# A change to a kernel

A Trainium2 kernel in Tile for eight cores. Each change is traced through the code before it is run; then its result is given, and at the end why.

## The inputs

From the reference program:

~~~python
D_MODEL = 2048
BATCH = 1
SEQ = 512
DEPTH = 1
N_META = 16
CONV_K = 4
GDN_HEADS = 8
GDN_DK = 128
GDN_DV = 128
GDN_CHUNK = 64
GLA_HEADS = 4
GLA_DK = 128
GLA_DV = 256
GLA_CHUNK = 16
GLA_GATE_RANK = 16
GLA_GATE_NORMALIZER = 16.0
GDN_QK = GDN_HEADS * GDN_DK
GDN_V = GDN_HEADS * GDN_DV
GLA_QK = GLA_HEADS * GLA_DK
GLA_V = GLA_HEADS * GLA_DV
MIX_WIDTH = GDN_V + GLA_V
D_FF = -(-8 * D_MODEL // (3 * 256)) * 256
IN_SPLITS = (2 * GDN_QK + GDN_V, GDN_V, GDN_HEADS, GDN_HEADS, GLA_QK, GLA_QK, GLA_V, GLA_V, GLA_GATE_RANK)
D_IN = sum(IN_SPLITS)
IN_OFFSETS = tuple(int(i) for i in np.cumsum(IN_SPLITS)[:-1])
NORM_EPS = 1e-6
kernel_name = "hybrid_gdn_gla_meta_block"
_first_inputs = setup_float32
_narrow_inputs = setup_float32
~~~

The reference program's inputs, by name, type and shape, before any split over the cores:

~~~text
x: bfloat16 [1, 512, 2048]
meta_tokens: bfloat16 [16, 2048]
attn_norm_w: bfloat16 [1, 2048]
w_in: bfloat16 [1, 2048, 7200]
gdn_conv_w: bfloat16 [1, 4, 3072]
gdn_a_log: bfloat16 [1, 8]
gdn_dt_bias: bfloat16 [1, 8]
gdn_norm_w: bfloat16 [1, 128]
gla_gate_w2: bfloat16 [1, 16, 512]
gla_gate_b: bfloat16 [1, 512]
gla_norm_w: bfloat16 [1, 256]
w_out: bfloat16 [1, 2048, 2048]
ffn_norm_w: bfloat16 [1, 2048]
w_gate: bfloat16 [1, 2048, 5632]
w_up: bfloat16 [1, 2048, 5632]
w_down: bfloat16 [1, 5632, 2048]
final_norm_w: bfloat16 [2048]
~~~

## The kernel

This version passes the check below. Parts that the changes do not touch are left out, as marked.

~~~python
from concourse import mybir
import concourse.bass as bass
F32, BF, U16 = mybir.dt.float32, mybir.dt.bfloat16, mybir.dt.uint16
ALU = mybir.AluOpType
AF = mybir.ActivationFunctionType
ALL = ("core_a", "core_b", "hbm")
QUAD = ("core_a", "core_b")
GROUPS = [list(range(8))]
def input_shard_spec():
    return {
        "gdn_a_log": (None, ALL),
        "gdn_dt_bias": (None, ALL),
        "gla_gate_w2": (None, None, QUAD),
        "gla_gate_b": (None, QUAD),
        "ffn_norm_w": (None, ALL),
        "final_norm_w": (ALL,),
# ... lines 17 to 23 stand in the diff
    V, A, P, T = nc.vector, nc.scalar, nc.gpsimd, nc.tensor
    EPS = 1e-6
    pid = nc.partition_id()
    lh = pid // 2
    hf = pid % 2
    HALF = [(0, 272), (272, 256)]
    CH = [[0, 1, 2], [3, 4]]
    import contextlib
# ... lines 32 to 48 stand in the diff
        def pj(shape, dt=F32):
            return pt(shape, "pj", dt)
        def pl(shape, dt=F32):
            return pt(shape, "pl", dt)
        act = A.activation
        def rsqrt(dst, src, scale, ln, post=None):
            act(ln, src, AF.Ln, scale=scale, bias=eps_t[0 : src.shape[0]])
            if post is None:
                act(dst, ln, AF.Exp, scale=-0.5)
            else:
                act(dst, ln, AF.Exp, scale=-0.5, bias=post)
        def sigmoid(x, n):
            c = tmp([128, n], BF, "sc")
            V.tensor_scalar_max(c[:], x, -40.0)
            e = tmp([128, n], F32, "se")
            act(e[:], c[:], AF.Exp, scale=-1.0)
            act(e[:], e[:], AF.Ln, bias=1.0)
# ... lines 66 to 73 stand in the diff
        w2 = sb([17, 128], BF, "w2")
        w_s = sb([128, 16, 32], BF, "w_s")
        xin = ins["x"][0].rearrange("(t p) d -> p t d", p=128)
        w_in = ins["w_in"][0].rearrange("(k p) c -> p k c", p=128)
        S = nc.sync
# ... lines 79 to 85 stand in the diff
        A.dma_start(out=rows[12:13], in_=ins["gdn_norm_w"][:, :])
        A.dma_start(out=rows[13:14], in_=ins["gla_norm_w"][:, bass.ds(hf * 128, 128)])
        A.dma_start(out=rows[14:16], in_=ins["ffn_norm_w"][0].rearrange("(k p) -> k p", p=128))
        def load_w(name, off, width=128):
            t = sb([128, 16, width], BF, name)
            S.dma_start(out=t[:], in_=w_in[:, :, off])
            return t
        w_k = load_w("w_k", bass.ds(pid * 128 + 1024, 128))
        w_q = load_w("w_q", bass.ds(pid * 128, 128))
        w_v = load_w("w_v", bass.ds(pid * 128 + 2048, 128))
        S.dma_start(out=w_s[:, :, 0:16], in_=w_in[:, :, 7184:7200])
        S.dma_start(out=w_s[:, :, 16:32], in_=w_in[:, :, 4096:4112])
        S.dma_start(out=sc2[:, 0:1], in_=ins["gdn_a_log"][0:1, 0:1].broadcast_to([128, 1]))
        S.dma_start(out=sc2[:, 1:2], in_=ins["gdn_dt_bias"][0:1, 0:1].broadcast_to([128, 1]))
        S.dma_start(out=x_sb[2][:], in_=xin[:, 2])
        S.dma_start(out=x_sb[3][:], in_=xin[:, 3])
        w_z = load_w("w_z", bass.ds(pid * 128 + 3072, 128))
        S.dma_start(out=w2[0:16], in_=ins["gla_gate_w2"][0])
        S.dma_start(out=w2[16:17], in_=ins["gla_gate_b"][:, :])
        w_gk = load_w("w_gk", bass.ds(lh * 128 + 4624, 128))
        w_gq = load_w("w_gq", bass.ds(lh * 128 + 4112, 128))
        w_gv = sb([128, 16, 2, 128], BF, "w_gv")
        S.dma_start(out=w_gv[:, :, 0], in_=w_in[:, :, bass.ds(pid * 128 + 5136, 128)])
        S.dma_start(out=w_gv[:, :, 1], in_=w_in[:, :, bass.ds(lh * 256 + (1 - hf) * 128 + 5136, 128)])
        w_gr = load_w("w_gr", bass.ds(pid * 128 + 6160, 128))
        x_own = sb([128, 4, 256], BF, "x_own")
        S.dma_start(out=x_own[:], in_=xin[:, :, bass.ds(pid * 256, 256)])
        fw = sb([128, 256], BF, "fw")
        S.dma_start(out=fw[:], in_=ins["final_norm_w"][:].unsqueeze(0).broadcast_to([128, 256]))
# ... lines 115 to 198 stand in the diff
        V.tensor_copy(vecA[:], pr[:])
        vec = sb([128, 16], F32, "vec")
        diag = sb([128, 12, 128], BF, "diag")
        def row_consts():
            pr = pl([128, 16], BF)
            T.transpose(pr[:], rows[:], ident[0:16, 0:16])
            V.tensor_copy(vec[:], pr[:])
            for i in range(12):
                V.tensor_scalar_mul(diag[:, i], ident[:], vec[:, i : i + 1])
        nea = sb([128, 1], F32, "nea")
# ... lines 209 to 256 stand in the diff
        gq = sb([128, 528], BF, "gq")
        gk = sb([128, 528], BF, "gk")
        zs = sb([128, 512], BF, "zs")
        rs_ = sb([128, 512], BF, "rs_")
        s32 = sb([32, 640], F32, "s32")
        P.memset(s32[:], 0.0)
        lrT = sb([17, 640], BF, "lrT")
        P.memset(lrT[:], 1.0)
        v_gla = sb([128, 6, 256], BF, "v_gla")
# ... lines 266 to 268 left out
        for t in (qT, kT, vT):
            P.memset(t[:, 16:128], 0.0)
        MAINC = [(16, 256), (272, 256)]
        def proj(w, c0, n):
            p = pj([128, n])
            for kt in range(16):
                T.matmul(p[:], lhsT=w[:, kt], rhs=xT[:, kt, c0 : c0 + n], start=(kt == 0), stop=(kt == 15))
# ... lines 276 to 280 left out
        def proj_small(h):
            c0, n = HALF[h]
            p = pj([32, n])
            for kt in range(16):
                T.matmul(p[:], lhsT=w_s[:, kt], rhs=xT[:, kt, c0 : c0 + n], start=(kt == 0), stop=(kt == 15))
            for (a, b), dst in padded(s32, h):
                V.tensor_mul(dst, p[:, a:b], rb[0:32, c0 + a : c0 + b])
            for (_, src), (_, dst) in zip(padded(s32, h), padded(lrT, h)):
                V.tensor_copy(dst[0:16], src[0:16])
        silu = {}
        def proj_conv(i, h):
            c0, n = HALF[h]
            w = (w_q, w_k, w_v)[i]
            p = proj(w, c0, n)
            V.tensor_mul(raw[i][:, 3 + c0 : 3 + c0 + n], p[:], rb[:, c0 : c0 + n])
            pc = pl([128, n])
            for k in range(4):
                T.matmul(pc[:], lhsT=diag[:, 4 * i + k], rhs=raw[i][:, c0 + k : c0 + k + n], start=(k == 0), stop=(k == 3))
            sg = sigmoid(pc[:], n)
            if i == 2:
                for (a, b), dst in padded(vT, h):
                    V.tensor_mul(dst, sg[:, a:b], pc[:, a:b])
            else:
                s = tmp([128, n], BF, f"silu{i}{h}")
                V.tensor_mul(s[:], sg[:], pc[:])
                silu[i, h] = s
        def l2norm(i, h):
            c0, n = HALF[h]
            dstt = (qT, kT)[i]
            s = silu[i, h]
            sq = tmp([128, n], BF, "l2sq")
            V.tensor_mul(sq[:], s[:], s[:])
            pn = pl([128, n])
            T.matmul(pn[:], lhsT=ones_b[:], rhs=sq[:], start=True, stop=True)
            ln = tmp([128, n], F32, "l2ln")
            ex = tmp([128, n], BF, "l2ex")
            rsqrt(ex[:], pn[:], 1.0, ln[:], lq_t[:] if i == 0 else None)
            for (a, b), dst in padded(dstt, h):
                V.tensor_mul(dst, s[:, a:b], ex[:, a:b])
        def proj_gqk(h):
            c0, n = HALF[h]
            m0, mn = MAINC[h]
            p = proj(w_gk, c0, n)
            V.tensor_mul(gk[:, c0 : c0 + n], p[:], rb[:, c0 : c0 + n])
            p = proj(w_gq, m0, mn)
            V.scalar_tensor_tensor(out=gq[:, m0 : m0 + mn], in0=p[:], scalar=128.0**-0.5, in1=rb[:, m0 : m0 + mn], op0=ALU.mult, op1=ALU.mult)
        def proj_gv(h):
            for c in CH[h]:
                m = 16 if c == 0 else 128
                cs = 0 if c == 0 else 16 + 128 * (c - 1)
# ... lines 331 to 337 stand in the diff
            x = tmp([128, mn], BF, "xr")
            V.tensor_mul(x[:], p[:], rb[:, m0 : m0 + mn])
            sg = sigmoid(x[:], mn)
            V.scalar_tensor_tensor(out=dst[:, 256 * h : 256 * h + 256], in0=sg[:], scalar=vec[:, col : col + 1], in1=x[:], op0=ALU.mult, op1=ALU.mult)
# ... lines 342 to 347 left out
        mx = [sb([128, 2, 256], BF, f"mx{h}") for h in range(2)]
        def c3(t, n):
            return t.unsqueeze(1).broadcast_to([128, n, 128])
        st = [None, None]
        def gdn_intra(h):
            def at(shape, dt=F32):
                return pt(shape, f"g{h}", dt)
            def tm(shape, dt, tag):
                return tmp(shape, dt, tag + str(h))
            chs = CH[h]
            n = len(chs)
            main = [i for i, c in enumerate(chs) if c > 0]
            pab = at([128, n, 32])
            for i, c in enumerate(chs):
                T.transpose(pab[:, i], s32[:, 128 * c : 128 * c + 128], ident_f[0:32, 0:32])
            sm = tm([128, 8, n], F32, "sm")
            y, m_, sp, g, beta, nbeta = (sm[:, j] for j in range(6))
            vm = vmask[:, 0:n] if h == 0 else vmask[:, 1:3]
            ab = tm([128, n, 2], F32, "absel")
# ... lines 367 to 370 left out
            act(sp, m_, AF.Exp)
            act(sp, sp, AF.Ln, bias=1.0)
            V.scalar_tensor_tensor(out=sp, in0=y, scalar=0.0, in1=sp, op0=ALU.max, op1=ALU.add)
            V.scalar_tensor_tensor(out=g, in0=sp, scalar=nea[:], in1=vm, op0=ALU.mult, op1=ALU.mult)
            act(beta, ab[:, :, 1], AF.Exp, scale=-1.0)
            V.tensor_scalar_add(beta, beta, 1.0)
# ... lines 377 to 404 stand in the diff
            cs = 128 * chs[0]
            V.tensor_mul(qd[:].rearrange("p a b -> p (a b)"), qT[:, cs : cs + 128 * n], eg[:].rearrange("p a b -> p (a b)"))
            pk = at([128, n, 128], BF)
            for i, c in enumerate(chs):
                T.transpose(pk[:, i], kT[:, 128 * c : 128 * c + 128], ident[:])
            kbg, kd, vb = (tm([128, n, 128], BF, nm) for nm in ("kbg", "kd", "vb"))
            for i in range(n):
                act(kbg[:, i], pk[:, i], AF.Copy, scale=beg[:, i : i + 1])
            V.tensor_mul(kd[:], pk[:], ec[:, 1].unsqueeze(2).broadcast_to([128, n, 128]))
            pv = at([128, n, 128], BF)
            for i, c in enumerate(chs):
                T.transpose(pv[:, i], vT[:, 128 * c : 128 * c + 128], ident[:])
            for i in range(n):
                act(vb[:, i], pv[:, i], AF.Copy, scale=beta[:, i : i + 1])
            pkk = at([128, n, 128])
            for i, c in enumerate(chs):
# ... lines 421 to 428 left out
            QKT = tm([128, n, 128], BF, "QKT")
# ... lines 430 to 464 left out
            for s_ in (8, 16, 32, 64):
# ... lines 466 to 473 left out
                TT = tm([128, n, 128], BF, "TTm")
# ... lines 475 to 479 left out
        def gdn_scan(h):
            def at(shape, dt=F32):
                return pt(shape, f"g{h}", dt)
            chs = CH[h]
            TT, vb, nw, qd, QKT, kd, ec = st[h]
            po = at([128, 256])
            mi = 0
            for i, c in enumerate(chs):
                pu = at([128, 128])
                T.matmul(pu[:], lhsT=TT[:, i], rhs=vb[:, i], start=True, stop=False)
                T.matmul(pu[:], lhsT=nw[:, i], rhs=S_b[:], start=False, stop=True)
                vn = tmp([128, 128], BF, f"vn{h}")
                V.tensor_copy(vn[:], pu[:])
                if c > 0:
                    T.matmul(po[:, 128 * mi : 128 * mi + 128], lhsT=S_b[:], rhs=qd[:, i], start=True, stop=False)
                    T.matmul(po[:, 128 * mi : 128 * mi + 128], lhsT=vn[:], rhs=QKT[:, i], start=False, stop=True)
                    mi += 1
                pS = at([128, 128])
                T.matmul(pS[:], lhsT=kd[:, i], rhs=vn[:], start=True, stop=True)
                V.scalar_tensor_tensor(out=S_b[:], in0=S_f[:], scalar=ec[:, 2, i : i + 1], in1=pS[:], op0=ALU.mult, op1=ALU.add)
                V.scalar_tensor_tensor(out=S_f[:], in0=S_f[:], scalar=ec[:, 2, i : i + 1], in1=pS[:], op0=ALU.mult, op1=ALU.add)
            o_norm([po[:]], 128.0, zs[:, 256 * h : 256 * h + 256], mx[h][:, 0], at)
        def o_norm(parts, width, gate, dst, at):
            pn = at([128, 256])
            for j, p in enumerate(parts):
                sq = tmp([128, 256], BF, "osq")
                act(sq[:], p, AF.Square)
                T.matmul(pn[:], lhsT=ones_b[:], rhs=sq[:], start=(j == 0), stop=(j == len(parts) - 1))
            ln = tmp([128, 256], F32, "oln")
            rr = tmp([128, 256], BF, "orr")
            rsqrt(rr[:], pn[:], 1.0 / width, ln[:])
            t = tmp([128, 256], BF, "ot")
            V.tensor_mul(t[:], rr[:], gate)
# ... lines 513 to 519 stand in the diff
            nch = len(chs)
            py = at([128, nch, 128])
            for i, c in enumerate(chs):
                T.matmul(py[:, i], lhsT=lrT[:, 128 * c : 128 * c + 128], rhs=w2[:], start=True, stop=True)
            ab = tmp([128, nch, 128], F32, "gab")
            ng = tmp([128, nch, 128], F32, "gng")
            V.tensor_scalar_min(ng[:], py[:], 0.0)
            V.scalar_tensor_tensor(out=ab[:], in0=ng[:], scalar=2.0, in1=py[:], op0=ALU.mult, op1=ALU.subtract)
            act(ab[:], ab[:], AF.Exp)
            act(ab[:], ab[:], AF.Ln, bias=1.0)
            V.tensor_sub(la_t[:, chs[0] : chs[0] + nch], ng[:], ab[:])
            if h == 0:
                pe = at([128, 16])
                T.matmul(pe[:], lhsT=la_t[0:16, 0], rhs=Mc[0:16, 8, 0:16], start=True, stop=True)
                E = tmp([128, 16], F32, "Em")
                act(E[:], pe[:], AF.Exp, scale=1.0 / 16)
                km = tmp([128, 16], BF, "km")
                V.tensor_mul(km[:], E[:], gk[:, 0:16])
                pk = at([16, 128], BF)
                T.transpose(pk[:], km[:], ident[:])
                kmt = tmp([16, 128], BF, "kmt")
                A.copy(kmt[:], pk[:])
                p = at([128, 256])
                T.matmul(p[:], lhsT=kmt[:], rhs=v_gla[0:16, 0], start=True, stop=True)
                V.tensor_copy(SG_f[:], p[:])
                A.copy(SG_b[:], p[:])
            mains = [c for c in chs if c > 0]
            q, k = gq[:, m0 : m0 + 256], gk[:, m0 : m0 + 256]
            q2, k2 = (t.rearrange("p (c t) -> p c t", c=2) for t in (q, k))
            def expo(l0, nl):
                p = at([128, nl, 2, 128])
                for i, c in enumerate(mains):
                    T.matmul(p[:, :, i], lhsT=la_t[:, c], rhs=Mc[:, l0 : l0 + nl], start=True, stop=True)
                return p
            pe = expo(7, 2)
            E2 = tmp([128, 2, 2, 128], BF, "gE2")
# ... lines 556 to 569 stand in the diff
                T.matmul(p[:, i], lhsT=k2[:, i], rhs=q2[:, i], start=True, stop=True)
# ... lines 571 to 579 stand in the diff
                        return t.rearrange("p c (b t h) -> p (c b) t h", t=2, h=hh)
# ... lines 581 to 590 stand in the diff
                for d in range(2):
                    o = pod[:, d, 128 * i : 128 * i + 128]
                    T.matmul(o, lhsT=SG_b[:, 128 * d : 128 * d + 128], rhs=qg[:, i], start=True, stop=False)
                    T.matmul(o, lhsT=v_gla[:, c, 128 * d : 128 * d + 128], rhs=sc[:, i], start=False, stop=True)
                p = at([128, 256])
                T.matmul(p[:], lhsT=kdt[:, i], rhs=v_gla[:, c], start=True, stop=True)
                V.scalar_tensor_tensor(out=SG_b[:], in0=SG_f[:], scalar=eg[:, i : i + 1], in1=p[:], op0=ALU.mult, op1=ALU.add)
                V.scalar_tensor_tensor(out=SG_f[:], in0=SG_f[:], scalar=eg[:, i : i + 1], in1=p[:], op0=ALU.mult, op1=ALU.add)
            o_norm(po, 256.0, rs_[:, 256 * h : 256 * h + 256], mx[h][:, 1], at)
        def exchange(dst, src, stream, **kw):
            with tc.collective(replica_groups=GROUPS, shared_outs=[dst], sems=1, stream=stream) as cc:
                (recv,) = cc.sems
                inc = cc.remote_dma_broadcast_einops(dst, src, remote_sem=recv, **kw)
                cc.wait_inc(recv, inc, acquire=[dst])
        def allgather(dst, src, stream):
            exchange(dst, src, stream, repeat="R p f -> S p R f")
        def alltoall(dst, src, stream):
            exchange(dst, src, stream, rearrange="R p S f -> S p R f")
        xoT = sb([128, 2, 512], BF, "xoT", "xm")
        def own_x():
            for j in range(2):
                p = pj([128, 512], BF)
                for t in range(4):
                    T.transpose(p[:, 128 * t : 128 * t + 128], x_own[:, t, 128 * j : 128 * j + 128], ident[:])
                V.tensor_copy(xoT[:, j], p[:])
        def split2(dst, n, s):
            m = s.shape[1]
            V.tensor_copy(dst[:, n : n + m], s)
# ... lines 619 to 697 stand in the diff
            allgather(G3[c], pay2[c][:], f"fin{c}")
            V.tensor_reduce(out=s[:], in_=G3[c][:, :, 256:258], axis=mybir.AxisListType.XY, op=ALU.add)
            rsqrt(r[:], s[:], 1.0 / 2048, ln[:])
# ... lines 701 to 742 stand in the diff
        rb2a = sb([128, 2, 256], F32, "rb2a", "rb")
# ... lines 744 to 749 stand in the diff
        outproj(1)
# ... lines 751 to 764 stand in the diff
~~~

## The check

Each version is built for the chip and then run in the instruction-level simulator with its race detector on. The run must end, and the outputs must be finite and agree with the reference within bounds. A version can fail by a data race, a semaphore race, a deadlock, NaN or inf, wrong values, a read of memory that it has not written, or a refusal by the build. The simulator fills memory that was never written with NaN and refuses most reads of bytes that still belong to an earlier tile. Tile gives a tile its slot at its first write; tiles of one tag take their slots in the order in which the code first writes them, while other ready work may be reordered; a deadlock over slots is found when the kernel is built.

## Change 1, to the kernel above

~~~diff
--- before.py
+++ after.py
@@ -17,7 +17,7 @@
         "w_out": (None, None, ALL),
         "w_gate": (None, None, ALL),
         "w_up": (None, None, ALL),
-        "w_down": (None, ALL, None),
+        "w_down": (None, None, ALL),
     }
 def kernel(tc, ins, outs):
     nc = tc.nc
@@ -32,17 +32,23 @@
     es = contextlib.ExitStack()
     with es:
         cst = es.enter_context(tc.sbuf_pool(name="cst", bufs=1))
-        wk = es.enter_context(tc.sbuf_pool(name="wk", bufs=2))
+        cm = es.enter_context(tc.sbuf_pool(name="cm", bufs=2))
         ps = es.enter_context(tc.psum_pool(name="ps", bufs=1))
+        wks = contextlib.ExitStack()
+        es.enter_context(wks)
+        wk = wks.enter_context(tc.sbuf_pool(name="wk", bufs=1))
         def sb(shape, dt, name, tag=None):
             return cst.tile(shape, dt, name=name, tag=tag or name)
-        TWO = set("gX osq xr sc se ss vn0 vn1 Tm0 TTm0 Tm1 TTm1 ft1 ft2".split())
-        ALIAS = {"hf": "oln", "l2ln": "gab", "hsq": "osq", "l2sq": "ss", "l2ex": "ss"}
+        TWO = set("gX osq vn0 vn1 Tm0 TTm0 Tm1 TTm1".split())
+        CM = set("xr sc se ss ft1 ft2".split())
+        ALIAS = {"l2ln": "gab", "gE2": "gng", "l2sq": "ss", "l2ex": "ss"}
         for h_ in "01":
             for a, b in dict(X2="eg", X2T="N", X="P1", XT="P1T", P2="D", P2T="DT", Y="D", nw="P4").items():
                 ALIAS[a + h_] = b + h_
         def tmp(shape, dt, tag, bufs=None):
             tg = ALIAS.get(tag, tag)
+            if tg in CM:
+                return cm.tile(shape, dt, name=tag, tag=tg, bufs=2)
             return wk.tile(shape, dt, name=tag, tag=tg, bufs=bufs or (2 if tg in TWO else 1))
         def pt(shape, tag, dt=F32):
             return ps.tile(shape, dt, name=tag, tag=tag, bufs=2)
@@ -66,8 +72,10 @@
             s = tmp([128, n], BF, "ss")
             act(s[:], e[:], AF.Exp, scale=-1.0)
             return s
-        x_sb = [sb([128, 2048], BF, f"xs{t}") for t in range(4)]
-        xm = sb([16, 2048], BF, "xm")
+        x_all = sb([128, 16 * 640], BF, "x_all", "xs")
+        x_sb = [x_all[:, 2048 * t : 2048 * t + 2048] for t in range(4)]
+        xm = sb([128, 2048], BF, "xm")
+        nc.vector.memset(xm[:], 0.0)
         rows = sb([16, 128], BF, "rows")
         rowsA = sb([16, 128], BF, "rowsA")
         sc2 = sb([128, 2], BF, "sc2")
@@ -79,7 +87,7 @@
         A.preload_act_table_set("natural_log_exp_and_others")
         S.dma_start(out=rowsA[:], in_=ins["attn_norm_w"][0].rearrange("(k p) -> k p", p=128))
         S.dma_start(out=x_sb[0][:], in_=xin[:, 0])
-        S.dma_start(out=xm[:], in_=ins["meta_tokens"][:, :])
+        S.dma_start(out=xm[112:128], in_=ins["meta_tokens"][:, :])
         S.dma_start(out=x_sb[1][:], in_=xin[:, 1])
         for i in range(3):
             A.dma_start(out=rows[4 * i : 4 + 4 * i], in_=ins["gdn_conv_w"][0, :, bass.ds(pid * 128 + 1024 * i, 128)])
@@ -115,84 +123,87 @@
         w_o = sb([128, 16, 256], BF, "w_o")
         S.dma_start(out=w_o[:], in_=ins["w_out"][0].rearrange("(k p) c -> p k c", p=128))
         w_g = [sb([128, 4, 640], BF, f"w_g{k}") for k in range(4)]
-        w_u = []
         gsrc = ins["w_gate"][0].rearrange("(k p) c -> p k c", p=128)
         usrc = ins["w_up"][0].rearrange("(k p) c -> p k c", p=128)
         w_d = []
         def load_gate_up():
+            t = sb([128, 16, 640], BF, "w_u", "xs")
             for k in range(4):
                 S.dma_start(out=w_g[k][:], in_=gsrc[:, 4 * k : 4 * k + 4, 0:640])
-            for k in range(4):
-                t = sb([128, 4, 640], BF, f"w_u{k}", f"xs{k}")
-                S.dma_start(out=t[:], in_=usrc[:, 4 * k : 4 * k + 4, 0:640])
-                w_u.append(t)
+                S.dma_start(out=t[:, 4 * k : 4 * k + 4], in_=usrc[:, 4 * k : 4 * k + 4, 0:640])
+            return t
         def load_wgu():
             t = sb([128, 16, 2, 64], BF, "w_gu", "junk")
             S.dma_start(out=t[:, :, 0], in_=gsrc[:, :, 640:704])
             S.dma_start(out=t[:, :, 1], in_=usrc[:, :, 640:704])
             return t
         def load_wd():
+            src = ins["w_down"][0].rearrange("(r q) c -> q r c", r=8)
             for k in range(6):
-                t = sb([128, 2048], BF, f"w_d{k}", ("w_q", "w_k", "w_v", "w_gq", "w_gk", "w_z")[k])
+                t = sb([128, 8, 256], BF, f"w_d{k}", ("w_q", "w_k", "w_v", "w_z", "w_gk", "w_gq")[k])
                 kp = 128 if k < 5 else 64
-                S.dma_start(out=t[0:kp], in_=ins["w_down"][0, 128 * k : 128 * k + kp])
+                if k == 5:
+                    V.memset(t[64:128], 0.0)
+                S.dma_start(out=t[0:kp], in_=src[128 * k : 128 * k + kp])
                 w_d.append(t)
         ones_f = sb([128, 128], F32, "ones_f")
         P.memset(ones_f[:], 1.0)
         ident_f = sb([128, 128], F32, "ident_f")
-        U_f = sb([128, 128], F32, "U_f")
-        SL_f = sb([128, 128], F32, "SL_f")
         def sel(out, in_, op, base, cm, pattern):
             P.affine_select(out=out, in_=in_, pattern=pattern, compare_op=op, fill=0.0, base=base, channel_multiplier=cm)
         sel(ident_f[:], ones_f[:], ALU.is_equal, 0, 1, [[-1, 128]])
         ident = sb([128, 128], BF, "ident")
         V.tensor_copy(ident[:], ident_f[:])
-        sel(U_f[:], ones_f[:], ALU.is_ge, 0, -1, [[1, 128]])
-        sel(SL_f[:], ones_f[:], ALU.is_gt, 0, 1, [[-1, 128]])
         ones_b = sb([128, 128], BF, "ones_b")
         V.memset(ones_b[:], 1.0)
         U_b = sb([128, 128], BF, "U_b")
         SL_b = sb([128, 128], BF, "SL_b")
         SU_b = sb([128, 128], BF, "SU_b")
-        V.tensor_copy(U_b[:], U_f[:])
-        V.tensor_copy(SL_b[:], SL_f[:])
-        V.tensor_sub(SU_b[:], U_b[:], ident[:])
+        Mc = sb([128, 9, 128], BF, "Mc")
+        vmask = sb([128, 3], F32, "vmask")
+        LEV = (64, 32, 16, 8, 4, 2, 1)
         bd = {1: ident, 128: ones_b}
-        for s_ in (2, 4, 8, 16, 32, 64):
-            t = sb([128, 128], BF, f"bd{s_}")
-            v = t[:].rearrange("p (b s) -> p b s", s=s_)
-            o = ones_b[:].rearrange("p (b s) -> p b s", s=s_)
-            nb = 128 // s_
-            sel(v, o, ALU.is_ge, 0, 1, [[-s_, nb], [0, s_]])
-            sel(v, v, ALU.is_ge, s_ - 1, -1, [[s_, nb], [0, s_]])
-            bd[s_] = t
         ML, MU = {}, {}
-        for h in (1, 2, 4, 8, 16, 32, 64):
-            d = sb([128, 128], BF, f"dd{h}", "ddt" if h < 8 else None)
-            V.tensor_sub(d[:], bd[2 * h][:], bd[h][:])
-            u = sb([128, 128], BF, f"mu{h}")
-            V.tensor_mul(u[:], d[:], SU_b[:])
-            MU[h] = u
-            ML[h] = d
-        LEV = (64, 32, 16, 8, 4, 2, 1)
-        Mc = sb([128, 9, 128], BF, "Mc")
-        for l, h in enumerate(LEV):
-            mv = Mc[:, l].rearrange("p (b t h) -> p b t h", t=2, h=h)
-            sl = SL_b[:].rearrange("p (b t h) -> p b t h", t=2, h=h)
-            ub = U_b[:].rearrange("p (b t h) -> p b t h", t=2, h=h)
-            bh = bd[h][:].rearrange("p (b t h) -> p b t h", t=2, h=h)
-            for t, src in ((0, sl), (1, ub)):
-                (V if l % 2 else P).tensor_mul(mv[:, :, t], src[:, :, t], bh[:, :, t])
-        P.tensor_copy(Mc[:, 7], U_b[:])
-        P.tensor_copy(Mc[:, 8], SL_b[:])
-        vmask = sb([128, 3], F32, "vmask")
-        P.memset(vmask[:], 1.0)
-        sel(vmask[:, 0:1], vmask[:, 0:1], ALU.is_gt, 16, -1, [[0, 1]])
+        def late_consts():
+            sel(U_b[:], ones_b[:], ALU.is_ge, 0, -1, [[1, 128]])
+            sel(SL_b[:], ones_b[:], ALU.is_gt, 0, 1, [[-1, 128]])
+            P.tensor_sub(SU_b[:], U_b[:], ident[:])
+            for s_ in (2, 4, 8, 16, 32, 64):
+                t = sb([128, 128], BF, f"bd{s_}")
+                v = t[:].rearrange("p (b s) -> p b s", s=s_)
+                o = ones_b[:].rearrange("p (b s) -> p b s", s=s_)
+                nb = 128 // s_
+                sel(v, o, ALU.is_ge, 0, 1, [[-s_, nb], [0, s_]])
+                sel(v, v, ALU.is_ge, s_ - 1, -1, [[s_, nb], [0, s_]])
+                bd[s_] = t
+            for h in (1, 2, 4, 8, 16, 32, 64):
+                d = sb([128, 128], BF, f"dd{h}", "ddt" if h < 8 else None)
+                P.tensor_sub(d[:], bd[2 * h][:], bd[h][:])
+                u = sb([128, 128], BF, f"mu{h}")
+                P.tensor_mul(u[:], d[:], SU_b[:])
+                MU[h] = u
+                ML[h] = d
+            for l, h in enumerate(LEV):
+                mv = Mc[:, l].rearrange("p (b t h) -> p b t h", t=2, h=h)
+                sl = SL_b[:].rearrange("p (b t h) -> p b t h", t=2, h=h)
+                ub = U_b[:].rearrange("p (b t h) -> p b t h", t=2, h=h)
+                bh = bd[h][:].rearrange("p (b t h) -> p b t h", t=2, h=h)
+                for t, src in ((0, sl), (1, ub)):
+                    P.tensor_mul(mv[:, :, t], src[:, :, t], bh[:, :, t])
+            P.tensor_copy(Mc[:, 7], U_b[:])
+            P.tensor_copy(Mc[:, 8], SL_b[:])
+            P.memset(vmask[:], 1.0)
+            sel(vmask[:, 0:1], vmask[:, 0:1], ALU.is_gt, 16, -1, [[0, 1]])
         eps_t = sb([128, 1], F32, "eps_t")
         V.memset(eps_t[:], EPS)
         lq_t = sb([128, 1], F32, "lq_t")
         import math
         V.memset(lq_t[:], -0.5 * math.log(128.0))
+        wz = sb([128, 512], BF, "wz", "raw0")
+        V.memset(wz[:], 0.0)
+        pw_ = ps.tile([128, 512], F32, name="warm", tag="g1", bufs=2)
+        for _ in range(20):
+            T.matmul(pw_[:], lhsT=wz[:, 0:128], rhs=wz[:], start=True, stop=True)
         pr = pl([128, 16], BF)
         T.transpose(pr[:], rowsA[:], ident[0:16, 0:16])
         vecA = sb([128, 16], F32, "vecA")
@@ -209,48 +220,62 @@
         dtb = sb([128, 1], F32, "dtb")
         ssq = sb([128, 5], F32, "ssq")
         rst = sb([128, 5], F32, "rst")
+        rst0 = sb([16, 1], F32, "rst0")
         rb = sb([128, 528], F32, "rb")
         V.memset(ssq[:], 1.0)
         def stats(t):
-            src, n = (xm, 16) if t == 0 else (x_sb[t - 1], 128)
+            src = xm if t == 0 else x_sb[t - 1]
+            n = 128
             if t in (0, 1, 3):
                 junk = sb([128, 2048], BF, "junk")
                 act(junk[0:n], src[:], AF.Square, accum_out=ssq[0:n, t : t + 1])
             else:
-                junk = sb([128, 2048], BF, f"junkv{t}", "G2_1")
+                junk = sb([128, 2048], BF, f"junkv{t}", "G2_1" if t < 3 else "xm")
                 V.scalar_tensor_tensor(out=junk[0:n], in0=src[:], scalar=1.0, in1=src[:], op0=ALU.mult, op1=ALU.mult, accum_out=ssq[0:n, t : t + 1])
         xT = sb([128, 16, 528], BF, "xT")
         lns = sb([128, 8], F32, "lns")
-        def bcast_cols(dst, cols, widths, ptile):
-            p = ptile([128, sum(widths)])
+        def hilo(src, nm):
+            n = src.shape[1]
+            t = cst.tile([128, 2, n], BF, name=nm, tag=nm)
+            V.tensor_copy(t[:, 0], src)
+            V.tensor_sub(t[:, 1], src, t[:, 0])
+            return t
+        def bcast_cols(dst, src, sels, ptile, nm):
+            hl = hilo(src, nm)
+            p = ptile([128, sum(x.shape[1] for x in sels)])
             o = 0
-            for c, n in zip(cols, widths):
-                T.matmul(p[:, o : o + n], lhsT=c.broadcast_to([n, 128]), rhs=ident_f[0:n, 0:n], start=True, stop=True)
+            for c, x in enumerate(sels):
+                n = x.shape[1]
+                for t in range(2):
+                    T.matmul(p[:, o : o + n], lhsT=hl[:, t, c : c + 1].broadcast_to([128, 128]), rhs=x, start=(t == 0), stop=(t == 1))
                 o += n
             A.copy(dst, p[:])
+            return hl
         def prep(h):
             c0, n = HALF[h]
             for kt in range(16):
-                p = (pj, pl)[kt % 2]([128, n], BF)
-                o = 0
-                if h == 0:
-                    T.transpose(p[:, 0:16], xm[:, kt * 128 : kt * 128 + 128], ident[0:16, 0:16])
-                    o = 16
-                for t in range(2):
-                    T.transpose(p[:, o + 128 * t : o + 128 + 128 * t], x_sb[2 * h + t][:, kt * 128 : kt * 128 + 128], ident[:])
+                p = (pj, pl)[kt % 2]([128, 384], BF)
+                blocks = [xm, x_sb[0], x_sb[1]] if h == 0 else [x_sb[2], x_sb[3]]
+                for t, b in enumerate(blocks):
+                    T.transpose(p[:, 128 * t : 128 * t + 128], b[:, kt * 128 : kt * 128 + 128], ident[:])
+                o = 112 if h == 0 else 0
                 if kt % 2:
-                    act(xT[:, kt, c0 : c0 + n], p[:], AF.Copy, scale=vecA[:, kt : kt + 1])
+                    act(xT[:, kt, c0 : c0 + n], p[:, o : o + n], AF.Copy, scale=vecA[:, kt : kt + 1])
                 else:
-                    V.tensor_scalar_mul(xT[:, kt, c0 : c0 + n], p[:], vecA[:, kt : kt + 1])
+                    V.tensor_scalar_mul(xT[:, kt, c0 : c0 + n], p[:, o : o + n], vecA[:, kt : kt + 1])
             cs = CH[h]
             for t in cs:
                 stats(t)
             a, b = cs[0], cs[-1] + 1
             rsqrt(rst[:, a:b], ssq[:, a:b], 1.0 / 2048, lns[:, a:b])
             if h == 0:
-                bcast_cols(rb[:, 0:272], [rst[0:16, 0:1], rst[:, 1:2], rst[:, 2:3]], [16, 128, 128], pl)
+                hl = bcast_cols(rb[:, 0:272], rst[:, 0:3], [ident[:, 112:128], ident[:], ident[:]], pl, "rhl0")
+                p = pl([16, 1])
+                for t in range(2):
+                    T.matmul(p[:], lhsT=ident[:, 112:128], rhs=hl[:, t, 0:1], start=(t == 0), stop=(t == 1))
+                V.tensor_copy(rst0[:], p[:])
             else:
-                bcast_cols(rb[:, 272:528], [rst[:, 3:4], rst[:, 4:5]], [128, 128], pl)
+                bcast_cols(rb[:, 272:528], rst[:, 3:5], [ident[:], ident[:]], pl, "rhl1")
         raw = [sb([128, 531], BF, f"raw{i}") for i in range(3)]
         for r_ in raw:
             V.memset(r_[:, 0:3], 0.0)
@@ -331,7 +356,7 @@
                 p = pj([m, 256])
                 for kt in range(16):
                     T.matmul(p[:], lhsT=xT[:, kt, cs : cs + m], rhs=w_gv[:, kt].rearrange("p a c -> p (a c)"), start=(kt == 0), stop=(kt == 15))
-                act(v_gla[0:m, c], p[:], AF.Copy, scale=rst[0:m, c : c + 1])
+                act(v_gla[0:m, c], p[:], AF.Copy, scale=rst0[:] if c == 0 else rst[:, c : c + 1])
         def proj_gate(w, dst, col, h):
             m0, mn = MAINC[h]
             p = proj(w, m0, mn)
@@ -377,28 +402,38 @@
             V.reciprocal(beta, beta)
             V.tensor_mul(beta, beta, vm)
             V.tensor_scalar_mul(nbeta, beta, -1.0)
-            Gu = tm([128, n, 128], F32, "Gu")
+            ghl = tm([128, 2, n], BF, "ghl")
+            glo = tm([128, n], F32, "glo")
+            V.tensor_copy(ghl[:, 0], g)
+            V.tensor_sub(glo[:], g, ghl[:, 0])
+            V.tensor_copy(ghl[:, 1], glo[:])
+            Gu = tm([128, 2, n, 128], BF, "Gu")
             for i in range(n):
-                V.tensor_scalar_mul(Gu[:, i], U_f[:], g[:, i : i + 1])
+                V.tensor_scalar_mul(Gu[:, 0, i], U_b[:], g[:, i : i + 1])
+                V.tensor_scalar_mul(Gu[:, 1, i], U_b[:], glo[:, i : i + 1])
             pD, pDT = at([128, n, 128]), at([128, n, 128])
+            def gsum(out, lhsT):
+                for t in range(2):
+                    T.matmul(out.rearrange("p a b -> p (a b)"), lhsT=lhsT, rhs=Gu[:, t].rearrange("p a b -> p (a b)"), start=(t == 0), stop=(t == 1))
             for i in range(n):
-                T.matmul(pD[:, i], lhsT=Gu[:, i], rhs=SL_f[:], start=True, stop=True)
-            T.matmul(pDT[:].rearrange("p a b -> p (a b)"), lhsT=SL_f[:], rhs=Gu[:].rearrange("p a b -> p (a b)"), start=True, stop=True)
+                for t in range(2):
+                    T.matmul(pD[:, i], lhsT=Gu[:, t, i], rhs=SL_b[:], start=(t == 0), stop=(t == 1))
+            gsum(pDT[:], SL_b[:])
             D, DT = tm([128, n, 128], BF, "D"), tm([128, n, 128], BF, "DT")
             act(D[:], pD[:], AF.Exp)
             act(DT[:], pDT[:], AF.Exp)
             V.tensor_mul(D[:], D[:], c3(SL_b[:], n))
             V.tensor_mul(DT[:], DT[:], c3(U_b[:], n))
             pc = at([128, 3, n])
-            T.matmul(pc[:, 0], lhsT=U_f[:], rhs=g, start=True, stop=True)
-            T.matmul(pc[:, 1], lhsT=SL_f[:], rhs=g, start=True, stop=True)
-            T.matmul(pc[:, 2], lhsT=ones_f[:], rhs=g, start=True, stop=True)
+            for j, m in enumerate((U_b, SL_b, ones_b)):
+                for t in range(2):
+                    T.matmul(pc[:, j], lhsT=m[:], rhs=ghl[:, t], start=(t == 0), stop=(t == 1))
             ec = tm([128, 3, n], F32, "ec")
             act(ec[:], pc[:], AF.Exp)
             beg = tm([128, n], F32, "beg")
             V.tensor_mul(beg[:], beta, ec[:, 0])
             pg = at([128, n, 128])
-            T.matmul(pg[:].rearrange("p a b -> p (a b)"), lhsT=ones_f[:], rhs=Gu[:].rearrange("p a b -> p (a b)"), start=True, stop=True)
+            gsum(pg[:], ones_b[:])
             eg = tm([128, n, 128], BF, "eg")
             act(eg[:], pg[:], AF.Exp)
             qd = tm([128, n, 128], BF, "qd")
@@ -513,7 +548,8 @@
             V.tensor_mul(dst, parts[0], t[:])
         la_t = sb([128, 5, 128], BF, "la_t")
         def gla(h):
-            at = pl
+            def at(shape, dt=F32):
+                return pt(shape, f"g{1 - h}", dt)
             c0, n = HALF[h]
             m0, mn = MAINC[h]
             chs = CH[h]
@@ -556,14 +592,16 @@
             act(E2[:], pe[:], AF.Exp, scale=1.0 / 16)
             eg = tmp([128, 2], F32, "geg")
             act(eg[:], pe[:, 0, :, 127], AF.Exp, scale=1.0 / 16)
+            Xs = []
+            for l0 in (0, 2, 4, 6):
+                nl = min(2, 7 - l0)
+                pe = expo(l0, nl)
+                X = tmp([128, 2, 2, 128], BF, "gX", 4)
+                act(X[:, 0:nl], pe[:], AF.Exp, scale=1.0 / 16)
+                Xs.append(X)
             qg, kd = tmp([128, 2, 128], BF, "gqg"), tmp([128, 2, 128], BF, "gkd")
+            V.tensor_mul(kd[:], E2[:, 1], k2)
             V.tensor_mul(qg[:], E2[:, 0], q2)
-            V.tensor_mul(kd[:], E2[:, 1], k2)
-            pk = at([128, 2, 128], BF)
-            for i in range(2):
-                T.transpose(pk[:, i], kd[:, i], ident[:])
-            kdt = tmp([128, 2, 128], BF, "gkdt")
-            A.copy(kdt[:], pk[:])
             sc = tmp([128, 2, 128], BF, "gsc")
             p = at([128, 2, 128])
             for i in range(2):
@@ -571,9 +609,8 @@
             V.tensor_mul(sc[:], p[:], c3(ident[:], 2))
             for l0 in (0, 2, 4, 6):
                 nl = min(2, 7 - l0)
-                pe = expo(l0, nl)
-                X = tmp([128, 2, 2, 128], BF, "gX")
-                act(X[:, 0:nl], pe[:], AF.Exp, scale=1.0 / 16)
+                X = Xs[l0 // 2]
+                p = at([128, nl, 2, 128])
                 for j in range(nl):
                     hh = LEV[l0 + j]
                     def vv(t):
@@ -581,10 +618,15 @@
                     x = X[:, j]
                     V.tensor_mul(vv(x)[:, :, 0], vv(x)[:, :, 0], vv(k2)[:, :, 0])
                     V.tensor_mul(vv(x)[:, :, 1], vv(x)[:, :, 1], vv(q2)[:, :, 1])
-                    p = at([128, 2, 128])
                     for i in range(2):
-                        T.matmul(p[:, i], lhsT=x[:, i], rhs=x[:, i], start=True, stop=True)
-                    V.copy_predicated(sc[:], MU[hh][:].bitcast(U16).unsqueeze(1).broadcast_to([128, 2, 128]), p[:])
+                        T.matmul(p[:, j, i], lhsT=x[:, i], rhs=x[:, i], start=True, stop=True)
+                for j in range(nl):
+                    V.copy_predicated(sc[:], MU[LEV[l0 + j]][:].bitcast(U16).unsqueeze(1).broadcast_to([128, 2, 128]), p[:, j])
+            pk = at([128, 2, 128], BF)
+            for i in range(2):
+                T.transpose(pk[:, i], kd[:, i], ident[:])
+            kdt = tmp([128, 2, 128], BF, "gkdt")
+            A.copy(kdt[:], pk[:])
             pod = at([128, 2, 256])
             po = [pod[:, 0], pod[:, 1]]
             for i, c in enumerate(mains):
@@ -619,79 +661,71 @@
             V.tensor_sub(dst[:, n + m : n + 2 * m], s, dst[:, n : n + m])
         def outproj(h):
             g = G1[h].rearrange("p r (t n) -> p r t n", t=2)
+            hft = sb([128, 2, 256], F32, f"hft{h}", "s32")
+            hsq = sb([128, 2, 256], BF, f"hsq{h}", "lrT")
             sqs = []
             for j in range(2):
                 p = pj([128, 256])
                 for t in range(2):
                     for r in range(8):
                         T.matmul(p[:], lhsT=w_o[:, 8 * t + r, 128 * j : 128 * j + 128], rhs=g[:, r, t], start=(t == 0 and r == 0), stop=(t == 1 and r == 7))
-                hf_ = tmp([128, 256], F32, "hf")
-                V.tensor_add(hf_[:], p[:], xoT[:, j, 256 * h : 256 * h + 256])
-                sq = tmp([128, 256], BF, "hsq")
-                act(sq[:], hf_[:], AF.Square)
+                hf_ = hft[:, j]
+                V.tensor_add(hf_, p[:], xoT[:, j, 256 * h : 256 * h + 256])
+                sq = hsq[:, j]
+                act(sq, hf_, AF.Square)
                 sqs.append(sq)
-                V.tensor_scalar_mul(pay[h][:, 256 * j : 256 * j + 256], hf_[:], vec[:, 14 + j : 15 + j])
-                A.copy(hb[h][:, j], hf_[:])
-            pq = pt([128, 2], f"g{h}")
+                V.tensor_scalar_mul(pay[h][:, 256 * j : 256 * j + 256], hf_, vec[:, 14 + j : 15 + j])
+                A.copy(hb[h][:, j], hf_)
+            pq = pj([128, 2])
             for i in range(2):
                 for j in range(2):
                     T.matmul(pq[:, i : i + 1], lhsT=sqs[j][:, 128 * i : 128 * i + 128], rhs=ones_b[:, 0:1], start=(j == 0), stop=(j == 1))
             split2(pay[h], 512, pq[:])
         def ffn_norm(h):
-            s, r, ln = (tmp([128, 2], F32, f"{nm}{h}") for nm in ("fss", "frs", "fln"))
+            s, r, ln = (sb([128, 2], F32, f"{nm}{h}") for nm in ("fss", "frs", "fln"))
             V.tensor_reduce(out=s[:], in_=G2[h][:, :, 512:516].rearrange("p r (a c) -> p c r a", a=2), axis=mybir.AxisListType.XY, op=ALU.add)
             rsqrt(r[:], s[:], 1.0 / 2048, ln[:])
-            bcast_cols(rb2[h], [r[:, 0:1], r[:, 1:2]], [128, 128], lambda sh: pt(sh, f"g{h}"))
+            bcast_cols(rb2[h], r[:], [ident[:], ident[:]], pj, f"fhl{h}")
         def gateup(h):
             g = G2[h]
             def pf(shape):
-                return pt(shape, f"g{h}")
+                return pt(shape, ("pl", "g0")[h])
             def mm(p, w):
                 for kt in range(16):
                     T.matmul(p, lhsT=w(kt), rhs=g[:, kt // 2, 256 * (kt % 2) : 256 * (kt % 2) + 256], start=(kt == 0), stop=(kt == 15))
-            for ct in range(6):
+            V.memset(actt[h][64:128, 0], 0.0)
+            for j, ct in enumerate((5, 0, 1, 2, 3, 4)):
                 t1, t2 = tmp([128, 256], BF, "ft1"), tmp([128, 256], BF, "ft2")
                 pg_ = pf([128, 256])
                 if ct < 5:
                     mm(pg_[:], lambda kt: w_g[kt // 4][:, kt % 4, 128 * ct : 128 * ct + 128])
                     V.tensor_mul(t1[:], pg_[:], rb2[h])
                     pu_ = pf([128, 256])
-                    mm(pu_[:], lambda kt: w_u[kt // 4][:, kt % 4, 128 * ct : 128 * ct + 128])
+                    mm(pu_[:], lambda kt: w_u[:, kt, 128 * ct : 128 * ct + 128])
                     s1 = sigmoid(t1[:], 256)
                     V.tensor_mul(s1[:], s1[:], t1[:])
                     V.tensor_mul(t2[:], pu_[:], rb2[h])
-                    V.tensor_mul(actt[h][:, ct], s1[:], t2[:])
+                    V.tensor_mul(actt[h][:, j], s1[:], t2[:])
                 else:
                     mm(pg_[:], lambda kt: w_gu[:, kt].rearrange("p a c -> p (a c)"))
                     V.tensor_mul(t1[:], pg_[:], rb2[h])
                     s1 = sigmoid(t1[:], 256)
                     V.tensor_mul(s1[0:64], s1[0:64], t1[0:64])
-                    V.tensor_mul(actt[h][0:64, 5], s1[0:64], t1[64:128])
+                    V.tensor_mul(actt[h][0:64, j], s1[0:64], t1[64:128])
+                if j % 3 == 2:
+                    a = j // 3
+                    allgather(GA[h][a][:].rearrange("p r j n -> p r (j n)"), actt[h][:, 3 * a : 3 * a + 3].rearrange("p j n -> p (j n)"), f"act{h}{a}")
         def down(c):
             h, i = c // 2, c % 2
-            for s_ in range(8):
-                p = (pj, pl)[h]([128, 2, 128])
-                for q in range(2):
-                    ct = 2 * s_ + q
-                    for k in range(6):
-                        kp = 128 if k < 5 else 64
-                        T.matmul(p[:, q], lhsT=w_d[k][0:kp, 128 * ct : 128 * ct + 128], rhs=actt[h][0:kp, k, 128 * i : 128 * i + 128], start=(k == 0), stop=(k == 5))
-                if s_ % 2:
-                    V.tensor_copy(sendd[c][:, s_], p[:].rearrange("p a b -> p (a b)"))
-                else:
-                    A.copy(sendd[c][:, s_], p[:].rearrange("p a b -> p (a b)"))
-            alltoall(recvd[c], sendd[c][:], f"a2a{c}")
-        def final(c):
-            h, i = c // 2, c % 2
-            ss, s, r, ln = (tmp([128, 1], F32, f"{nm}{c}") for nm in ("zss", "zs2", "zr2", "zln"))
-            p = pt([128, 256], f"g{h}")
-            rv = recvd[c].rearrange("p r (q t) -> p r q t", q=2)
-            for q in range(2):
-                o = p[:, 128 * q : 128 * q + 128]
-                T.matmul(o, lhsT=hb[h][:, q, 128 * i : 128 * i + 128], rhs=ident[:], start=True, stop=False)
-                for r_ in range(8):
-                    T.matmul(o, lhsT=rv[:, r_, q], rhs=ident[:], start=False, stop=(r_ == 7))
-            jk = tmp([128, 256], BF, "osq")
+            p = pt([128, 256], "pj")
+            for j, k in enumerate((5, 0, 1, 2, 3, 4)):
+                for r in range(8):
+                    T.matmul(p[:], lhsT=GA[h][j // 3][:, r, j % 3, 128 * i : 128 * i + 128], rhs=w_d[k][:, r], start=(j == 0 and r == 0), stop=(j == 5 and r == 7))
+                if j == 0:
+                    for q in range(2):
+                        T.matmul(p[:, 128 * q : 128 * q + 128], lhsT=hb[h][:, q, 128 * i : 128 * i + 128], rhs=ident[:], start=False, stop=False)
+            ss, s, r, ln = (sb([128, 1], F32, f"{nm}{c}") for nm in ("zss", "zs2", "zr2", "zln"))
+            jk = sb([128, 256], BF, f"zjk{c}", "zs")
             act(jk[:], p[:], AF.Square, accum_out=ss[:])
             V.tensor_mul(pay2[c][:, 0:256], p[:], fw[:])
             split2(pay2[c], 256, ss[:])
@@ -701,42 +735,43 @@
             o = zo[h][:, i]
             V.tensor_scalar_mul(o, G3[c][:, :, 0:256], r[:])
             S.dma_start(out=outs[0][0, 128 * c : 128 * c + 128], in_=o.rearrange("p r f -> p (r f)"))
+        prep(0)
+        row_consts()
+        late_consts()
+        for i in (1, 0, 2):
+            proj_conv(i, 0)
+        proj_small(0)
         V.tensor_copy(dtb[:], sc2[:, 1:2])
         act(nea[:], sc2[:, 0:1], AF.Exp)
         V.tensor_scalar_mul(nea[:], nea[:], -1.0)
-        prep(0)
-        row_consts()
-        for i in (1, 0, 2):
-            proj_conv(i, 0)
-        proj_small(0)
         l2norm(1, 0)
         l2norm(0, 0)
         gdn_intra(0)
+        proj_gate(w_z, zs, 12, 0)
+        proj_gqk(0)
+        proj_gv(0)
+        proj_gate(w_gr, rs_, 13, 0)
+        gla(0)
+        gdn_scan(0)
+        G1 = [sb([128, 8, 512], BF, f"G1_{h}", ("G2_1", "xT")[h])[:] for h in range(2)]
+        allgather(G1[0], mx[0][:].rearrange("p a b -> p (a b)"), "g1a")
         prep(1)
         for i in (1, 0, 2):
             proj_conv(i, 1)
         proj_small(1)
         l2norm(1, 1)
         l2norm(0, 1)
-        proj_gate(w_z, zs, 12, 0)
-        gdn_scan(0)
         gdn_intra(1)
-        proj_gqk(0)
-        proj_gv(0)
-        proj_gate(w_gr, rs_, 13, 0)
-        gla(0)
-        G1 = [sb([128, 8, 512], BF, f"G1_{h}", ("G2_1", "xT")[h])[:] for h in range(2)]
-        allgather(G1[0], mx[0][:].rearrange("p a b -> p (a b)"), "g1a")
-        load_gate_up()
+        w_u = load_gate_up()
         w_gu = load_wgu()
+        own_x()
         proj_gate(w_z, zs, 12, 1)
-        gdn_scan(1)
         proj_gqk(1)
         proj_gv(1)
         proj_gate(w_gr, rs_, 13, 1)
-        own_x()
         load_wd()
         gla(1)
+        gdn_scan(1)
         allgather(G1[1], mx[1][:].rearrange("p a b -> p (a b)"), "g1b")
         pay = [sb([128, 516], BF, f"pay{h}", f"raw{h}") for h in range(2)]
         hb = [sb([128, 2, 256], BF, f"hb{h}", ("raw2", "qT")[h]) for h in range(2)]
@@ -744,6 +779,9 @@
         rb2 = [rb2a[:, 0], rb2a[:, 1]]
         actt = [sb([128, 6, 256], BF, f"act{h}", ("diag", "v_gla")[h]) for h in range(2)]
         G2 = [sb([128, 8, 516], BF, f"G2_{h}", ("w_gv", "G2_1")[h])[:] for h in range(2)]
+        wks.close()
+        lt = es.enter_context(tc.sbuf_pool(name="lt", bufs=1))
+        GA = [[lt.tile([128, 8, 3, 256], BF, name=f"GA0{a}", tag=f"GA0{a}") for a in range(2)], []]
         outproj(0)
         allgather(G2[0], pay[0][:], "g2a")
         ffn_norm(0)
@@ -751,14 +789,10 @@
         allgather(G2[1], pay[1][:], "g2b")
         ffn_norm(1)
         gateup(0)
+        GA[1] = [sb([128, 8, 3, 256], BF, f"GA1{a}", ("xT", "xs")[a]) for a in range(2)]
         gateup(1)
-        sendd = [sb([128, 8, 256], BF, f"sd{c}", ("w_gr", "xm")[c % 2]) for c in range(4)]
-        rd = [sb([128, 2, 8, 256], BF, f"rd{h}", ("w_gv", "w_o")[h]) for h in range(2)]
-        recvd = [rd[c // 2][:, c % 2] for c in range(4)]
         pay2 = [sb([128, 258], BF, f"py2{c}", ("kT", "vT", "gq", "gk")[c]) for c in range(4)]
-        G3a = sb([128, 4, 8, 258], BF, "G3a", "xT")
-        G3 = [G3a[:, c] for c in range(4)]
+        G3 = [sb([128, 8, 258], BF, f"G3_{c}", f"w_g{c}")[:] for c in range(4)]
         zo = [sb([128, 2, 8, 256], BF, f"zout{h}", "G2_1") for h in range(2)]
         for c in range(4):
             down(c)
-            final(c)
~~~

### Trace

1. Diff in order.
 - `w_down` is sharded on columns.
 - Pools: new `cm`; closable `wk`; TWO and ALIAS change.
 - `x_all` under tag `xs`; `xm` padded to 128 rows.
 - `w_u` is one tile; `w_d` becomes [128, 8, 256] per k.
 - `U_f`, `SL_f` dropped; masks move into `late_consts` on GpSimd. Warm-up matmuls in tag `g1`.
 - `hilo`, `bcast_cols`, `rst0` in bf16 pairs.
 - `gdn_intra` cumulative sums in bf16 pairs.
 - `gla` takes tag `g{1-h}`, four `gX` tiles.
 - `outproj`, `ffn_norm` leave `wk`; `gateup` gathers activations into `GA`; `down` absorbs `final`, and the all-to-all goes.
 - The main order changes, with `wks.close()` and pool `lt`.

2. Meta rows. `V`-side memset clears all of `xm`, then DMA fills `xm[112:128]`. In `prep(0)` the transposes fill 384 columns; `o = 112`, `n = 272`, so p[:, 112:384] is 16 meta tokens then 256 tokens, matching xT columns 0 to 271. In `prep(1)` 256 of 384 columns are written and read. Is any unwritten column read? No, the slices end at 384 and 256.

3. Do zero rows poison the norm? `stats(0)` gives ssq 0 in rows 0 to 111, so rst there is about 1000, finite. The selector `ident[:, 112:128]` multiplies those by zero and returns rows 112 to 127 in order. `rst0` gets [16, 1] by the same selector, at partitions 0 to 15, which is where `proj_gv` reads it for `c == 0`. Hi plus lo keeps about 16 bits of mantissa.

4. Tag `xs`: x_all (20480 bytes), w_u (16*640*2 = 20480), then GA1[1] (8*3*256*2 = 12288). x_all is last read in `prep(1)`, before `load_gate_up()`. GA1[1] is first written by the j = 5 gather of `gateup(1)`. Does that gather need a slot that w_u still holds? The last read of w_u is `mm(pu_...)` for ct 4, which is j = 5, and it stands before `if j % 3 == 2`. So release comes first, with no cycle. Had it been GA1[0], at j = 2, there would be one; GA1[0] uses `xT` (16896 bytes), whose G1_1 is last read in `outproj(1)`.

5. Other reused tags, by first write.
 - `G2_1`: junkv2, G1_0, G2_1, zout0, zout1; zout1 waits for the output DMAs of c = 0 and 1, already issued.
 - `xm`: xm, junkv4 in `prep(1)`, xoT in `own_x`, which follows.
 - `raw0`: wz, raw0, pay0. `s32`: s32 (last read in `gdn_intra(1)`), hft0, hft1; the readers of hft0 all sit in `outproj(0)`.
 - `w_g0..3` (5120 bytes) take G3 (4128) after `gateup(1)`.
 - `w_gq` takes w_d5 after `proj_gqk(1)`, and `load_wd()` stands later.

6. Does anything use `wk` after `wks.close()`? `outproj`, `ffn_norm` and `down` use `sb`; `gateup` asks for ft1 and ft2, and `sigmoid` for sc, se, ss, all in CM. `o_norm` is not called again. `wk` was the last SBUF pool opened, so closing is in stack order. Users of `wk` tiles precede `allgather(G1[1]...)`, whose result feeds `outproj(1)`. GA0 is first written after `gateup(0)` starts, which is behind that data chain locally; tile release covers the address reuse.

7. `late_consts` runs before `proj_conv` and `gdn_intra`, so U_b, SL_b, Mc, MU, vmask are written before the printed reads. All operands are SBUF, so GpSimd is legal as far as memory goes, since the Trainium skill's PSUM page bars that engine only from PSUM. `ddt` rotates dd1, dd2, dd4, each freed by its mu product. Whether omitted lines still name U_f or SL_f is not visible.

8. GDN sums. Gu[:, 0] is the bf16 of g under mask U, Gu[:, 1] the remainder; each pD[:, i] gets start at t = 0 and add at t = 1. Groups in a bank are opened and finished one after another, so a later `first_mm` cannot spoil an open one, which is the hazard the PSUM page describes. pc does the same for three j. Largest tile: 3*128*4 = 1536 bytes, one bank.

9. `gla` slots: g1 for h = 0. pe is read for E2 and `eg` before `pe` is rebound in the Xs loop. Each expo tile with nl = 2 is 2*2*128*4 = 2048 bytes, a bank. The last trip has nl = 1, and only X[:, 0:1] is written and read. Four gX slots hold all four X. Then pod keeps one slot, while p, p and pn use the other in turn. In `gdn_scan(0)` po keeps a g0 slot, pu and pS rotate. Could the tag swap deadlock? gla(0) finishes with g1 before `gdn_intra(1)` needs it; gla(1) takes g0 after scan(0). No cycle. E2 aliased to gng starts after `V.tensor_sub(la_t...)` frees ng.

10. Down projection. Row of w_down is r*704 + 128k + q, and `"(r q) c -> q r c"` with r = 8 gives that. j = 0 is ct 5: `V.memset(actt[h][64:128, 0], 0.0)` and `V.memset(t[64:128], 0.0)` clear the padding on both operands. j = 3 reads GA[h][1], index 0, weight k = 2; the gather sent ct 2 at j = 3. j = 5 is k = 4. Start is only at j = 0, r = 0; the hb matmuls come after those columns are written and add the transposed residual, giving tokens by 256 columns, matching `fw`. Stop is at j = 5, r = 7.

11. Collectives: the four a2a streams become act00, act01, act10, act11, each with its own destination and `sems=1`, twelve streams as before. All cores run the same order, and GA sources are written before each gather. Each destination is acquired by `cc.wait_inc(recv, inc, acquire=[dst])`.

12. Space: x_all equals the four former xs slots at 5120 each; U_f and SL_f free 1024 bytes; gX adds 2048, the gE2 alias takes some back. GA0 takes 24576 from the space of `wk`. The full total cannot be formed with lines left out.

13. Main order: nea and dtb are set before `gdn_intra(0)`. `proj_gqk(0)` and `proj_gv(0)` read xT below column 272, written by `prep(0)`. G1_1 is only named early; its first write is g1b.

14. No fault was found. The riskiest new access is the remote write of GA1[1] into w_u's bytes, closed by the order of the last `mm(pu_...)` before the j = 5 gather; next is GA0 in `wk`'s old space. Remaining doubt is space and the unseen lines. The forecast is a pass.

Verdict before the run: it passes the check (chance of passing: 77 in 100).

### Result

The version passed the check.

## Why change 1 passed

A near version deadlocked:

~~~text
concourse.bass_interp.DeadlockException: Deadlock detected!
Tile G1_1_1174 (needed by I-1934, InstRemoteDMABroadcastHostgenTriggerAnt from kernel.py::643) is waiting for a slot of tag 'xT' of pool 'cst' (bufs=1); all of that tag's slots are held by xT_220.
Tile act0_1943 (needed by I-2095, InstMemset from kernel.py::696) is waiting for a slot of tag 'diag' of pool 'cst' (bufs=1); all of that tag's slots are held by diag_212.
Tile junkv4_1246 (needed by I-1247, InstTensorScalarPtr from kernel.py::234) is waiting for a slot of tag 'G2_1' of pool 'cst' (bufs=1); all of that tag's slots are held by G1_0_1173.
[cut]
~~~

From that version to this one:

~~~diff
--- before.py
+++ after.py
@@ -231,5 +231,5 @@
                 act(junk[0:n], src[:], AF.Square, accum_out=ssq[0:n, t : t + 1])
             else:
-                junk = sb([128, 2048], BF, f"junkv{t}", "G2_1")
+                junk = sb([128, 2048], BF, f"junkv{t}", "G2_1" if t < 3 else "xm")
                 V.scalar_tensor_tensor(out=junk[0:n], in0=src[:], scalar=1.0, in1=src[:], op0=ALU.mult, op1=ALU.mult, accum_out=ssq[0:n, t : t + 1])
         xT = sb([128, 16, 528], BF, "xT")
@@ -719,9 +719,10 @@
             h, i = c // 2, c % 2
             p = pt([128, 256], "pj")
-            for q in range(2):
-                T.matmul(p[:, 128 * q : 128 * q + 128], lhsT=hb[h][:, q, 128 * i : 128 * i + 128], rhs=ident[:], start=True, stop=False)
             for j, k in enumerate((5, 0, 1, 2, 3, 4)):
                 for r in range(8):
-                    T.matmul(p[:], lhsT=GA[h][j // 3][:, r, j % 3, 128 * i : 128 * i + 128], rhs=w_d[k][:, r], start=False, stop=(j == 5 and r == 7))
+                    T.matmul(p[:], lhsT=GA[h][j // 3][:, r, j % 3, 128 * i : 128 * i + 128], rhs=w_d[k][:, r], start=(j == 0 and r == 0), stop=(j == 5 and r == 7))
+                if j == 0:
+                    for q in range(2):
+                        T.matmul(p[:, 128 * q : 128 * q + 128], lhsT=hb[h][:, q, 128 * i : 128 * i + 128], rhs=ident[:], start=False, stop=False)
             ss, s, r, ln = (sb([128, 1], F32, f"{nm}{c}") for nm in ("zss", "zs2", "zr2", "zln"))
             jk = sb([128, 256], BF, f"zjk{c}", "zs")
~~~

The place most easily broken is `stats(4)`, called from `prep(1)`, now that `allgather(G1[0], ...)` stands before it. The line that keeps it right is `"G2_1" if t < 3 else "xm"`: `junkv4` takes the slot of `xm`, whose readers all sit in `prep(0)`, and `xoT` follows in `own_x()`.

The near version gave `junkv4` tag `G2_1`, and its message says so: `junkv4_1246` waits while the slot is "held by G1_0_1173". `G1_0` is freed only by its readers in `outproj(0)`. Those come after `proj_conv(i, 1)` in tag `pj`, whose results are multiplied by `rb`, which needs `rst` and so `ssq` from `junkv4`. `hft0` also waits for `s32`, last read in `gdn_intra(1)`. The cycle closes; the stuck `G1_1` and `act0` are likely its consequences. The deciding rule is slots given in first-write order, as the code and the message show.

The second hunk closes a separate hazard, hidden by the deadlock and not run: with `start=True` for both `q`, the second clears the bits of the whole bank, by the PSUM page, so the first half's residual would be overwritten. Now the only start is at `j == 0 and r == 0`.

On a chip. No chip run of this version is shown, and a pass in the simulator leaves that open.

The trace in hindsight. Step 5 decided it: "`xm`: xm, junkv4 in `prep(1)`, xoT in `own_x`, which follows". It gave the order but not the cycle that tag `G2_1` would make. Step 10 closed the other risk with "Start is only at j = 0, r = 0". Two supporting sentences are false, though neither changes the forecast. In step 4, "Had it been GA1[0], at j = 2, there would be one" does not follow: the reads of `w_u` at j = 3 to 5 do not need that gather, so it would only wait for them while they run as other ready work. In step 6, `gateup(0)` is not "behind that data chain": it reads `G2[0]`, which comes from `outproj(0)` and not from `G1[1]`, so the reuse of the space of `wk` rests on the release of `wk` and not on that chain. Two closings are thin: step 14 cites only this core's `mm(pu_...)` order for a remote write, though the peers' readiness matters too, and step 7's "each freed by its mu product" rests on left-out readers of `ML`. The pass settles, for this check, the space doubt of step 12 and the omitted uses of `U_f` and `SL_f` in step 7.

To carry over. When a gather is moved ahead of a compute phase, list every later tile on the gathered buffer's tag and check that none is needed before that buffer's last reader can run. When two column groups are open at once in the same bank and quadrant, check that only the first matmul issued there has `start=True`.
